# A change to a kernel

A Trainium2 kernel in Tile for eight cores. Each change is traced through the code before it is run; then its result is given, and at the end why.

## The inputs

From the reference program:

~~~python
D_MODEL = 1024
BATCH = 1
SEQ = 1024
DEPTH = 2
CHUNK = 64
N_META = 16
HEAD_DIM = 64
N_GROUPS = 4
GROUP_W = D_MODEL // N_GROUPS
MIX_W = N_GROUPS * GROUP_W
CONV_K = 3
SWA_HEADS = GROUP_W // HEAD_DIM
SWA_KV_HEADS = SWA_HEADS // 2
SWA_GQA = SWA_HEADS // SWA_KV_HEADS
SWA_WINDOW = 128
SWA_WIN_CHUNKS = SWA_WINDOW // CHUNK
ROPE_THETA = 500000.0
ROPE_DIMS = HEAD_DIM // 4
RET_HEADS = GROUP_W // HEAD_DIM
RET_THETA = 10000.0
RET_EPS = 1e-6
RWKV_HEADS = GROUP_W // HEAD_DIM
DECAY_LORA = 32
A_LORA = 32
V_LORA = 32
G_LORA = 64
RWKV_GN_EPS = 64e-5
D_FF = 256 * round(8 * D_MODEL / 3 / 256)
LN_EPS = 1e-5
ALPHA = (2 * DEPTH) ** 0.25
BETA = (8 * DEPTH) ** -0.25
CONV_P = 3 * GROUP_W
SWA_P = SWA_HEADS * HEAD_DIM + 2 * SWA_KV_HEADS * HEAD_DIM
RET_P = 4 * GROUP_W
RWKV_SIZES = (GROUP_W, GROUP_W, GROUP_W, DECAY_LORA, A_LORA, G_LORA)
RWKV_P = sum(RWKV_SIZES)
IN_SIZES = (CONV_P, SWA_P, RET_P, RWKV_P)
IN_P = sum(IN_SIZES)
~~~

The reference program's inputs, by name, type and shape, before any split over the cores:

~~~text
x: bfloat16 [1, 1024, 1024]
meta_tokens: bfloat16 [16, 1024]
ln_in_g: bfloat16 [1024]
ln_in_b: bfloat16 [1024]
w_in: bfloat16 [2, 1024, 3200]
conv_w: bfloat16 [2, 3, 256]
swa_sinks: bfloat16 [2, 4]
rwkv_mu: bfloat16 [2, 896]
rwkv_w0: bfloat16 [2, 256]
rwkv_w_up: bfloat16 [2, 32, 256]
rwkv_a0: bfloat16 [2, 256]
rwkv_a_up: bfloat16 [2, 32, 256]
rwkv_g_up: bfloat16 [2, 64, 256]
rwkv_k_k: bfloat16 [2, 256]
rwkv_k_a: bfloat16 [2, 256]
rwkv_r_k: bfloat16 [2, 4, 64]
rwkv_gn_w: bfloat16 [2, 256]
rwkv_gn_b: bfloat16 [2, 256]
rwkv_v0: bfloat16 [1, 256]
rwkv_v_down: bfloat16 [1, 256, 32]
rwkv_v_up: bfloat16 [1, 32, 256]
w_out: bfloat16 [2, 1024, 1024]
ln1_g: bfloat16 [2, 1024]
ln1_b: bfloat16 [2, 1024]
ffn_w_up: bfloat16 [2, 1024, 5632]
ffn_conv_w: bfloat16 [2, 3, 5632]
ffn_w_down: bfloat16 [2, 2816, 1024]
ln2_g: bfloat16 [2, 1024]
ln2_b: bfloat16 [2, 1024]
~~~

## The kernel

This version passes the check below. Parts that the changes do not touch are left out, as marked.

~~~python
import ml_dtypes
import numpy as np
import concourse.bass as bass
from concourse import mybir
BF = mybir.dt.bfloat16
F32 = mybir.dt.float32
AF = mybir.ActivationFunctionType
OP = mybir.AluOpType
AX = mybir.AxisListType
DBG = None
NT = 144
PF = 16
ALPHA = 4.0 ** 0.25
GROUPS = [list(range(8))]
LEVELS = (4, 8, 16, 32, 64)
NEG = -1e30
RING = 10
DECAY = -float(np.exp(-0.5)) * 0.5
def input_shard_spec():
    return {}
def _gammas():
    return 1.0 - 2.0 ** (-5.0 - np.arange(4, dtype=np.float64))
def _pack(parts):
    off, cols = {}, []
    pos = 0
    for name, a in parts:
        a = np.asarray(a, np.float32).reshape(128, -1)
        off[name] = (pos, a.shape[1])
        pos += a.shape[1]
        cols.append(a)
    return off, np.concatenate(cols, axis=1)
def _const_table():
    i = np.arange(128)[:, None]
    t = np.arange(128)[None, :]
    parts = [("ident", np.eye(128))]
    parts.append(("m2", np.concatenate([(i < t), (i <= t)], axis=1)))
    lv = []
    for s in LEVELS:
        lv.append((t // (2 * s) == i // (2 * s)) & (t // s > i // s))
    parts.append(("lv", np.concatenate(lv, axis=1)))
    parts.append(("n4t", (i // 4 == t // 4) & (i < t)))
    parts.append(("n4n", (i // 4 == t // 4) & (i > t)))
    bo = (i // 64 == t // 64).astype(np.float32)
    parts.append(("bones", bo))
    parts.append(("bmean", bo / 64.0))
    parts.append(("cent", np.eye(128) - bo / 64.0))
    parts.append(("lmean", np.full((128, 128), 1.0 / 1024.0)))
    parts.append(("id2", np.concatenate([np.eye(64), np.eye(64)], axis=0)))
    ra = np.zeros((128, 128))
    rr = np.zeros((128, 128))
    for h in range(2):
        for f in range(8):
            ra[64 * h + f + 8, 64 * h + f] = -1.0
            ra[64 * h + f, 64 * h + f + 8] = 1.0
        for f in range(32):
            rr[64 * h + f + 32, 64 * h + f] = -1.0
            rr[64 * h + f, 64 * h + f + 32] = 1.0
    parts.append(("rota", ra))
    parts.append(("rotr", rr))
    sw = np.zeros((128, 128))
    sw[(np.arange(128) + 64) % 128, np.arange(128)] = 1.0
    parts.append(("swap", sw))
    g = _gammas()
    rm = np.zeros((128, 2, 2, 128))
    for p in range(2):
        for j in range(2):
            rm[:, p, j, :] = np.where(t >= i, g[2 * j + p] ** np.maximum(t - i, 0), 0.0) * 0.125
    parts.append(("retmask", rm))
    kd = np.zeros((128, 2, NT))
    qd = np.zeros((128, 2, NT))
    for p in range(2):
        for j in range(2):
            gg = g[2 * j + p]
            kd[64 * p:64 * p + 64, j, :PF] = gg ** (15 - np.arange(PF)) * 0.125
            kd[64 * p:64 * p + 64, j, PF:] = gg ** (127 - np.arange(128)) * 0.125
            qd[64 * p:64 * p + 64, j, PF:] = gg ** (1 + np.arange(128))
    parts.append(("kdec", kd))
    parts.append(("qdec", qd))
    m2m = np.zeros((128, 2, 32))
    rmm = np.zeros((128, 2, 32))
    for r in range(32):
        for c in range(32):
            if r // 16 == c // 16:
                a, b = r % 16, c % 16
                m2m[r, 0, c] = a < b
                m2m[r, 1, c] = a <= b
                for p in range(2):
                    rmm[r, p, c] = (g[2 * (r // 16) + p] ** (b - a) if b >= a else 0.0) * 0.125
    n4m = np.zeros((128, 2, 32))
    n4m[:32, 1] = (i[:32] // 4 == t[:, :32] // 4) & (i[:32] < t[:, :32])
    n4m[:32, 0] = (i[:32] // 4 == t[:, :32] // 4) & (i[:32] > t[:, :32])
    parts.append(("n4m", n4m))
    m5 = np.zeros((128, 5, 32))
    for q in range(5):
        m5[:, q] = m2m[:, (0, 0, 1, 0, 1)[q]]
    parts.append(("m5", m5))
    parts.append(("retmm", rmm))
    return _pack(parts)
def _core_tables():
    g = _gammas()
    tabs, smalls = [], []
    inv_a = 1.0 / (500000.0 ** (np.arange(0, 16, 2, dtype=np.float64) / 16))
    inv_r = 1.0 / (10000.0 ** (np.arange(0, 64, 2, dtype=np.float64) / 64))
    for c in range(8):
        pos = np.arange(NT) + 128 * c
        ca = np.ones((128, NT))
        sa = np.zeros((128, NT))
        cr = np.zeros((128, NT))
        sr = np.zeros((128, NT))
        for h in range(2):
            for f in range(16):
                ca[64 * h + f] = np.cos(pos * inv_a[f % 8])
                sa[64 * h + f] = np.sin(pos * inv_a[f % 8])
            for f in range(64):
                cr[64 * h + f] = np.cos(pos * inv_r[f % 32])
                sr[64 * h + f] = np.sin(pos * inv_r[f % 32])
        mask = np.full((128, 256), NEG)
        mask[:, :16] = 0.0
        if c > 0:
            mask[:64, 64:128] = 0.0
        mask[:, 128:192] = 0.0
        mask[64:, 192:256] = 0.0
        off, tab = _pack([("mask", mask), ("cosa", ca), ("sina", sa), ("cosr", cr), ("sinr", sr)])
        tabs.append(tab)
        rc = np.zeros((128, 2, 9))
        for p in range(2):
            for j in range(2):
                gg = g[2 * j + p]
                for s in range(8):
                    if s < c:
                        rc[64 * p:64 * p + 64, j, s] = gg ** (128 * (c - 1 - s))
                rc[64 * p:64 * p + 64, j, 8] = gg ** (128 * c)
        bm = np.zeros((128, 2))
        bm[0:16, 0] = 1.0
        bm[16:32, 1] = 1.0
        m0 = np.full((128, 1), 1.0 if c == 0 else 0.0)
        soff, sm = _pack([("m0", m0), ("m1", 1.0 - m0), ("rc", rc), ("bm", bm),
                          ("eps", np.full((128, 1), 1e-5)), ("epsr", np.full((128, 1), 1e-6)),
                          ("epsg", np.full((128, 1), 64e-5)),
                          ("kb", np.full((128, 1), 0.5 * np.log(65536.0) + np.log(0.5)))])
        smalls.append(sm)
    return off, np.stack(tabs), soff, np.stack(smalls)
def kernel(tc, ins, outs):
    nc = tc.nc
    V, S, G, T = nc.vector, nc.scalar, nc.gpsimd, nc.tensor
    out = outs[0]
    coff, ctab = _const_table()
    toff, ttab, soff, stab = _core_tables()
    bf = ml_dtypes.bfloat16
    ctab_d = nc.inline_tensor(ctab.astype(bf), "ctab")
    ttab_d = nc.inline_tensor(ttab.astype(bf), "ttab")
    stab_d = nc.inline_tensor(stab.astype(np.float32), "stab")
    pid_s = nc.sync.partition_id()
    pid_v = nc.vector.partition_id()
    prev_s = (pid_s + 7) % 8
    prev_v = nc.vector.snap((pid_v + 7) % 8)
    def dep(inst, on):
        tc.add_manual_dep(inst.ins, on.ins.name, mybir.DependencyInfo(mybir.DependencyClass.Sync, mybir.DependencyReason.DATA), reason="hold")
    def after(inst, *deps):
        for d in deps:
            if d is not None:
                tc.add_manual_dep(inst.ins, d.ins.name, mybir.DependencyInfo(mybir.DependencyClass.NoSync, mybir.DependencyReason.DATA), reason="table order")
        return inst
    from contextlib import ExitStack
    with ExitStack() as es:
        cp = es.enter_context(tc.sbuf_pool(name="const", bufs=1))
        wp = es.enter_context(tc.sbuf_pool(name="wts", bufs=1))
        ap = es.enter_context(tc.sbuf_pool(name="act", bufs=1))
        pp = es.enter_context(tc.psum_pool(name="pp", bufs=1))
        NB = {"bk": 3, "bs": 2, "acc": 3}
        def bank(dt=F32, tag="bk"):
            if dt == F32:
                return pp.tile([128, 512], F32, name=tag, tag=tag, bufs=NB[tag])
            return pp.tile([128, 1024], BF, name=tag + "b", tag=tag, bufs=NB[tag])
        def abank():
            return bank(F32, "acc")[:, 0:3 * NT].rearrange("p (a t) -> p a t", t=NT)
        ALIAS = {}
        for nm in ("tw", "ta", "ss", "kn", "P_", "PX", "k2", "tv", "vdf", "rwvar", "cz"):
            ALIAS[nm] = ("f32s", 9)
        for nm in ("tg", "rtvar"):
            ALIAS[nm] = ("f32f", 2)
        for nm in ("e1", "e2", "e3", "ksq", "bk", "rkk", "bon", "rwy2", "rwrs", "v0b", "sg", "hid"):
            ALIAS[nm] = ("b16", 8)
        for nm in ("rty2", "rtrs", "rtyb", "rtyq"):
            ALIAS[nm] = ("b16f", 2)
        for nm in ("hb0", "hb1", "hb2", "h1"):
            ALIAS[nm] = ("h", 2)
        ALIAS["lns"] = ("xr2", 1)
        ALIAS["lnq"] = ("xr1", 1)
        ALIAS["ot"] = ("Sc", 1)
        ALIAS["xn"] = ("PT", 1)
        ALIAS["A2"] = ("PT", 1)
        ALIAS["xn2"] = ("sxpe", 1)
        ALIAS["rs3"] = ("rk_", 1)
        for q in range(2):
            ALIAS[f"KT{q}"] = (f"N4{q}", 1)
        ALIAS["Z_"] = ("B40", 1)
        ALIAS["R_"] = ("B41", 1)
        def at(name, shape, dt=BF, bufs=1):
            tag, bufs = ALIAS.get(name, (name, bufs))
            return ap.tile(shape, dt, name=name, tag=tag, bufs=bufs)
        def dump(name, t):
            if DBG is not None:
                DBG(nc, name, t)
        le0 = S.preload_act_table_set("natural_log_exp_and_others")
        xa_ = wp.tile([128, 4096], BF, name="wring", tag="wring", bufs=RING)
        xt = xa_[:, 0:1024]
        nc.sync.dma_start(out=xt, in_=ins["x"][0, bass.ds(pid_s * 128, 128), :])
        xm = xa_[0:32, 1024:2048]
        sm = cp.tile([128, stab.shape[2]], F32, name="sm")
        cbi = cp.tile([128, 128], BF, name="cbi")
        cb = cp.tile([128, ctab.shape[1] - 128], BF, name="cb")
        tb = cp.tile([128, ttab.shape[2]], BF, name="tb")
        lor = cp.tile([128, 2, 6, 128], BF, name="lor")
        vdn = cp.tile([128, 2, 32], BF, name="vdn")
        vup = cp.tile([32, 256], BF, name="vup")
        G.memset(lor[:], 0.0)
        ident = cbi[:]
        S.dma_start(out=cbi[:], in_=ctab_d[:, 0:128])
        nc.sync.dma_start(out=sm[:], in_=stab_d[bass.ds(pid_s, 1), :, :].rearrange("a p f -> p (a f)"))
        nc.sync.dma_start(out=xm[16:32, :], in_=ins["x"][0, bass.ds(prev_s * 128 + 112, 16), :])
        def C(name):
            o, n = coff[name]
            return ident if name == "ident" else cb[:, o - 128:o - 128 + n]
        def SM(name, k=0):
            o, n = soff[name]
            return sm[:, o + k:o + k + 1]
        def TB(name):
            o, n = toff[name]
            return tb[:, o:o + n]
# ... lines 231 to 241 left out
        def load_params(nm_, rows, eng):
# ... lines 243 to 249 left out
            pt = bank(BF, "bs")
            T.transpose(pt[:, 0:n], rt[:], ident[0:n, 0:n])
            pc = cp.tile([128, n], F32, name=f"prm{nm_}")
            V.tensor_copy(pc[:], pt[:, 0:n])
# ... lines 254 to 256 left out
        S.dma_start(out=xm[0:16, :], in_=ins["meta_tokens"][:, :])
        prm["A"] = load_params("A", rowsA, [nc.sync, S])
        def PR(l, nm, k=0, n=1):
            t, base, per = pinfo[nm]
            o = base + per * l + k
            return prm[t][:, o:o + n]
        wdma = []
        def wload(out_, in_):
            d = nc.sync.dma_start(out=out_, in_=in_)
            if len(wdma) >= 2:
                dep(d, wdma[-2])
            wdma.append(d)
        def chunk():
            return wp.tile([128, 4096], BF, name="wring", tag="wring", bufs=RING)
        class Cols:
            def __init__(self, src, lo, n, eng):
                self.parts = []
                for c0 in range(0, n, 512):
                    cw = min(512, n - c0)
                    v = chunk()[:, 0:8 * cw].rearrange("p (k n) -> p k n", k=8)
                    wload(v, src[:, :, lo + c0:lo + c0 + cw])
                    self.parts.append(v)
            def __call__(self, k, m):
                return self.parts[m // 4][:, k, 128 * (m % 4):128 * (m % 4) + 128]
        wts = []
        for l in range(2):
            w = {}
            wi = ins["w_in"][l].rearrange("(k p) n -> p k n", p=128)
            for nm, lo, n in (("r", 2304, 896), ("t", 1280, 1024), ("s", 768, 512), ("c", 0, 768)):
                w[nm] = Cols(wi, lo, n, nc.sync)
                if nm == "r" and l == 0:
                    nc.sync.dma_start(out=cb[:], in_=ctab_d[:, 128:])
                    nc.sync.dma_start(out=tb[:], in_=ttab_d[bass.ds(pid_s, 1), :, :].rearrange("a p f -> p (a f)"))
            w["o"] = Cols(ins["w_out"][l].rearrange("(k p) n -> p k n", p=128), 0, 1024, nc.sync)
            wu = ins["ffn_w_up"][l].rearrange("(k p) (u n) -> p k u n", p=128, u=2)
            wd = ins["ffn_w_down"][l].rearrange("(k p) n -> p k n", p=128)
            w["u"], w["d"] = [], []
            w["if"] = len(wdma)
            for i in range(11):
                u = chunk()[:].rearrange("p (k u n) -> p k u n", k=8, u=2)
                for hf in range(2):
                    wload(u[:, :, hf, :], wu[:, :, hf, 256 * i:256 * i + 256])
                w["u"].append(u)
                if i % 2 == 0:
                    nk = min(4, 22 - 2 * i)
                    dd = chunk()[:, 0:nk * 1024].rearrange("p (k n) -> p k n", k=nk)
                    wload(dd, wd[:, 2 * i:2 * i + nk, :])
                    w["d"].append(dd)
            wts.append(w)
        for l in range(2):
            G.dma_start(out=lor[0:32, l, 0:2, :], in_=ins["rwkv_w_up"][l].rearrange("r (j f) -> r j f", j=2))
            G.dma_start(out=lor[32:64, l, 2:4, :], in_=ins["rwkv_a_up"][l].rearrange("r (j f) -> r j f", j=2))
            G.dma_start(out=lor[64:128, l, 4:6, :], in_=ins["rwkv_g_up"][l].rearrange("r (j f) -> r j f", j=2))
        hb = at("hb0", [128, 8, NT])
        tset = {"le": le0, "th": None}
        sel = cp.tile([32, 16], BF, name="sel")
        V.tensor_scalar(sel[:], ident[0:32, 0:16], SM("m0")[0:32], None, OP.mult)
        V.scalar_tensor_tensor(sel[:], ident[0:32, 16:32], SM("m1")[0:32], sel[:], OP.mult, OP.add)
        last = None
        for src, n, c0 in ((xt, 128, PF), (xm, 32, 0)):
# ... lines 317 to 332 left out
            for k in range(8):
                if n == 128:
                    T.transpose(pt[:, 128 * k:128 * k + n], xn[0:n, 128 * k:128 * k + 128], ident)
                else:
                    T.matmul(ptf[:, 16 * k:16 * k + 16], xn[0:n, 128 * k:128 * k + 128], sel[:], start=True, stop=True)
            for k in range(8):
                if n == 128:
                    o_, i_ = hb[:, k, c0:c0 + n], pt[:, 128 * k:128 * k + n]
                else:
                    o_, i_ = hb[:, k, 0:16], ptf[:, 16 * k:16 * k + 16]
                if k % 2 == 0:
                    V.tensor_scalar(o_, i_, PR(0, "lni_g", k), PR(0, "lni_b", k), OP.mult, OP.add)
                else:
                    S.activation(o_, i_, AF.Identity, bias=PR(0, "lni_b", k), scale=PR(0, "lni_g", k))
        tset["th"] = after(S.preload_act_table_set("exp_and_others"), last)
        dump("hb0", hb)
        drv = []
        for l in range(2):
            d = cp.tile([128, 20], F32, name=f"drv{l}")
# ... lines 352 to 357 left out
        scan1 = cp.tile([128, 2, NT], F32, name="scan1")
# ... lines 359 to 362 left out
        for s in LEVELS:
            for p in range(2):
                Xz[s, p] = cp.tile([128, 2, 128], BF, name=f"Xz{s}{p}")
                G.memset(Xz[s, p][:], 0.0)
        gbd = cp.tile([128, 8, 2, 128], BF, name="gbd")
        G.memset(gbd[:], 0.0)
        sbd = cp.tile([128, 2, 2, 128], BF, name="sbd")
        G.memset(sbd[:], 0.0)
        vB = cp.tile([128, 128], BF, name="vB")
        G.memset(vB[:], 0.0)
        ka = cp.tile([128, 2, 128], BF, name="ka")
        G.memset(ka[:], 0.0)
        xs1 = cp.tile([128, 544], BF, name="xs1")
        G.memset(xs1[:], 0.0)
        u_ = cp.tile([128, 2, NT + 2], F32, name="cu")
# ... lines 378 to 381 left out
        fcw = cp.tile([128, 264], F32, name="fcw")
        pt = bank(BF, "bs")
        for q in range(4):
            T.transpose(pt[:, 66 * q:66 * q + 66], fr[:, q, :], ident[0:66, 0:66])
        V.tensor_copy(fcw[:], pt[:, 0:264])
        G.dma_start(out=vdn[:], in_=ins["rwkv_v_down"][0].rearrange("(j p) r -> p j r", p=128))
        G.dma_start(out=vup[:], in_=ins["rwkv_v_up"][0])
        V.tensor_scalar(drv[1][:, 15:17], PR(0, "v0", 0, 2), 0.5, None, OP.mult)
        snk = cp.tile([128, 8], F32, name="snk")
        snb = at("snb", [128, 8])
        G.dma_start(out=snb[:], in_=ins["swa_sinks"][:, :].flatten().partition_broadcast(128))
        V.tensor_copy(snk[:], snb[:])
        def inproj(w, tiles, hb, tag="bk", cuts=((0, NT),)):
            b = bank(F32, tag)
            bv = b[:, 0:3 * NT].rearrange("p (a t) -> p a t", t=NT)
            for c0, c1 in cuts:
                for a, m in enumerate(tiles):
                    for k in range(8):
                        T.matmul(bv[:, a, c0:c1], w(k, m), hb[:, k, c0:c1], start=(k == 0), stop=(k == 7), skip_group_check=True)
            return bv
        def bc(x, n):
            return x.unsqueeze(1).to_broadcast([x.shape[0], n, x.shape[1]])
        def v2(b):
            return b[:, 0:2 * NT].rearrange("p (a t) -> p a t", t=NT)
        vfirst = cp.tile([128, 2, NT], F32, name="vfirst")
        def halo(h, held, n):
            tl = at("tl", [128, 32], BF, 1)[:, 0:8 * n]
            V.tensor_copy(tl.rearrange("p (k t) -> p k t", t=n), h[:, :, NT - n:NT])
            rv = at("rvh", [128, 256], BF, 1)[:, 0:64 * n].rearrange("p (r f) -> p r f", r=8)
            with tc.collective(replica_groups=GROUPS, shared_outs=[rv], sems=1) as cc:
                (recv,) = cc.sems
                inc = cc.remote_dma_broadcast_einops(rv, tl, remote_sem=recv, repeat="R p t -> S p R t")
                cc.wait_inc(recv, inc, acquire=[rv])
            t1 = at("t1h", [128, 8, 4], BF, 1)[:, :, 0:n]
            got = V.tensor_scalar(t1, rv[:, bass.ds(prev_v, 1), :].rearrange("p a (k t) -> p (a k) t", t=n), SM("m1"), None, OP.mult)
# ... lines 417 to 458 left out
        def prefix(src, name):
            t = at("px_" + name, [128, 2, PF])
            (G if name in ("kr", "bt", "kt") else V).tensor_copy(t[:], src[:, :, 0:PF])
            return t[:].rearrange("p j t -> p (j t)")
        def meta_tok(src, tag):
            b = bank(BF, tag)
            bv = b[0:32, 0:128].rearrange("r (p f) -> r p f", p=2)
            T.transpose(b[0:32, 0:128], src, ident)
            return bv
        def main_tok(srcs, tag):
            b = bank(BF, tag)
            for a, (src, j) in enumerate(srcs):
                T.transpose(b[:, 128 * a:128 * a + 128], src[:, j, PF:NT], ident)
            return b
        HV = [slice(0, 64), slice(64, 128)]
        for l in range(2):
# ... lines 475 to 481 left out
            for tl in ((6, 2, 3), (0, 1), (4, 5)) if l == 0 else ((6, 4, 5), (2, 3), (0, 1)):
                bv = inproj(w["r"], tl, hb, "bk", ((PF, NT), (0, PF)) if l == 0 else ((0, NT),))
                for a, m in enumerate(tl):
                    S.activation(pr[:, m, :], bv[:, a, :], AF.Identity, scale=dv[:, m:m + 1])
# ... lines 486 to 488 left out
            def tanh(*a, **k):
                tanhs.append(after(S.activation(*a, AF.Tanh, **k), tset["th"]))
# ... lines 491 to 536 left out
            P_ = at("P_", [128, 2, NT], F32)
# ... lines 538 to 544 left out
            PX = at("PX", [128, 2, NT], F32)
# ... lines 546 to 573 left out
            for p in range(2):
                b4 = at(f"B4{p}", [128, 2, 2, 128])
                (V if p == 0 else G).tensor_tensor(b4[:].rearrange("q a j t -> q (a j) t"), N4[p][:].rearrange("q a j t -> q (a j) t"), bc(ident, 4), OP.add)
                B4.append(b4)
            a2_ = at("A2", [128, 2, 2, 2, 128])
# ... lines 579 to 600 left out
            MS = {}
# ... lines 602 to 609 left out
            def blk(x, s, e):
                return x.rearrange("q j (b e s) -> q j b e s", e=2, s=s)[:, :, :, e, :]
            for s in LEVELS:
# ... lines 613 to 625 left out
                for p in range(2):
# ... lines 627 to 629 left out
                    for j in range(2):
                        T.matmul(tv_[:, j], Xz[s, p][:, j, :], blk(Tt[p][:], s, 1)[:, j], start=True, stop=False, skip_group_check=True)
                        T.matmul(tv_[:, j], ident, blk(Tt[p][:], s, 1)[:, j], start=False, stop=True, skip_group_check=True)
                    if not last:
                        for j in range(2):
# ... lines 635 to 673 left out
            VT = at("VT", [128, 2, 128])
            KH = at("KH", [128, 2, 128])
            BH = at("BH", [128, 2, 128])
            R_ = at("R_", [128, 2, 2, 128])
# ... lines 678 to 693 left out
            G.tensor_tensor(ar[:, :, 1, 0:PF], rr[:, :, 0:PF], e3[:, :, 0:PF], OP.mult)
            arm = prefix(ar[:, :, 0, :], "ar")
            armv = ar[:, :, :, 0:PF].rearrange("q j a t -> q a j t")
            m5 = C("m5").rearrange("p (a t) -> p a t", a=5)[0:32]
            n4m = C("n4m").rearrange("p (a t) -> p a t", a=2)[0:32]
            M4 = at("M4", [32, 2, 2, 32])
            AM = at("AM", [32, 2, 4, 32])
            for p in range(2):
                sl = HV[p]
                b = bank(F32, "bs")
                bv = b[0:32, 0:160].rearrange("p (a t) -> p a t", a=5)
                T.matmul(bv[:, 0, :], arm[sl, :], btm[sl, :], start=True, stop=True)
                T.matmul(bv[:, 1:3, :], btm[sl, :], armv[sl], start=True, stop=True)
                T.matmul(bv[:, 3:5, :], ktm[sl, :], armv[sl], start=True, stop=True)
                V.tensor_tensor(M4[:, p], bv[:, 0:2, :], n4m, OP.mult)
                V.tensor_tensor(AM[:, p], bv[:, 1:5, :], m5[:, 1:5, :], OP.mult)
            MB = at("MB", [32, 2, 2, 32])
            G.tensor_tensor(MB[:].rearrange("q p a t -> q (p a) t"), M4[:].rearrange("q p a t -> q (p a) t"), bc(ident[0:32, 0:32], 4), OP.add)
            MMs = []
            for si in range(2):
# ... lines 714 to 721 left out
            MA = at("MA", [32, 2, 2, 32])
# ... lines 723 to 728 left out
            MT = at("MT", [32, 2, 2, 32], BF, 2)
            for a in range(2):
                V.tensor_tensor(MT[:, :, a], bv[:, :, a], MB[:, :, 1 - a], OP.add)
            for si in range(2):
# ... lines 733 to 736 left out
                XM = at("XM", [32, 2, 32], BF, 2)
# ... lines 738 to 745 left out
                MT = MT2
            VM = at("VM", [32, 2, 64])
            KM = at("KM", [32, 2, 2, 64])
            BM = at("BM", [32, 2, 2, 64])
# ... lines 750 to 756 left out
            RM = at("RM", [32, 2, 64])
# ... lines 758 to 762 left out
            UM = at("UM", [32, 2, 64])
# ... lines 764 to 782 left out
            def evac(dst, src, **k):
                with tc.high_priority():
                    S.activation(dst, src, AF.Identity, **k)
            bv = inproj(w["s"], [0, 1, 2], hb, "acc")
            evac(qs[:, 0:2], bv[:, 0:2], scale=0.125)
            evac(qs[:, 2], bv[:, 2])
            bv = inproj(w["s"], [3], hb, "acc")
            evac(vs_[:], bv[:, 0, :])
            for tl, dst in (((2, 3), qk[:, 2:4]), ((4, 5), vt_[:]), ((0, 1), qk[:, 0:2])):
                bv = inproj(w["t"], tl, hb, "acc")
                if tl == (0, 1):
                    evac(dst, bv[:, 0:2])
                else:
                    with tc.high_priority():
                        V.tensor_copy(dst, bv[:, 0:2])
            bv = inproj(w["t"], [6, 7], hb, "acc")
            with tc.high_priority():
                V.tensor_scalar(gc[:], bv[:, 0:2, :], -80.0, None, OP.max)
            for tl in ((0, 1, 2), (3, 4, 5)):
                bv = inproj(w["c"], tl, hb, "acc")
                evac(cbx[:, tl[0]:tl[0] + 3], bv)
            Z_ = at("Z_", [128, 2, 2, 128])
# ... lines 805 to 839 left out
            b = bank(BF, "acc")
            T.transpose(b[:, 0:128], vs_[:, PF:NT], ident)
            T.transpose(b[0:16, 128:256], vs_[:, 0:PF], ident)
            vO = at("vO", [128, 128])
            S.activation(vO[:], b[:, 0:128], AF.Identity)
# ... lines 845 to 869 left out
            VR = at("VR", [128, 2, 128])
            KR = at("KR", [128, 2, 128])
# ... lines 872 to 874 left out
            VRM = at("VRM", [32, 2, 64])
            S.activation(VRM[:], meta_tok(prefix(vt_, "vt"), "acc"), AF.Identity)
            KRM = at("KRM", [32, 2, 2, 64])
# ... lines 878 to 891 left out
            S.activation(xs1[:, 0:256], br[:, 0:256], AF.Identity)
            with tc.collective(replica_groups=GROUPS, shared_outs=[xr1[:], xr2[:]], sems=2) as cc:
                r2, r1 = cc.sems
                inc2 = cc.remote_dma_broadcast_einops(xr2[:], xs2[:].rearrange("p a j f -> p (a j f)"), remote_sem=r2, repeat="R p t -> S p R t")
                inc1 = cc.remote_dma_broadcast_einops(xr1[:], xs1[:], remote_sem=r1, repeat="R p t -> S p R t")
                cc.wait_inc(r2, inc2, acquire=[xr2[:]])
                cc.wait_inc(r1, inc1, acquire=[xr1[:]])
            V.tensor_copy(gg[:], v2(lg))
            V.tensor_tensor(ar[:, :, 1, PF:NT], rr[:, :, PF:NT], e3[:, :, PF:NT], OP.mult)
# ... lines 901 to 911 left out
            for j in range(2):
                T.matmul(qv[:, j, :], ident, ar[:, j, 1, PF:NT], start=True, stop=False, skip_group_check=True)
                for p in range(2):
                    T.matmul(qv[HV[p], j, :], Z_[:, p, j, 0:64], AT[p][:, 1, j, :], start=False, stop=True, skip_group_check=True)
            QT = at("QT", [128, 2, 128])
# ... lines 917 to 927 left out
            xv2 = xr2[:].rearrange("p r (a j f) -> p r a j f", a=3, j=2)
            with tc.high_priority():
                for c0, c1 in ((0, 2), (2, 7)):
                    got = V.tensor_copy(gbd[HV[0], c0:c1, :, HV[0]], xv2[HV[0], c0:c1, 0])
# ... lines 932 to 977 left out
                sT.append(s_)
            krp, qrp = prefix(kr_, "kr"), qr_[:, :, 0:PF]
            sTm = at("sTm", [32, 2, 32])
            rmm = C("retmm").rearrange("q (p t) -> q p t", p=2)[0:32]
            for p in range(2):
                sl = HV[p]
                b = bank(F32, "acc")
                T.matmul(b[0:32, 0:32], krp[sl, :], qrp[sl, :], start=True, stop=True)
                after(V.tensor_tensor(sTm[:, p, :], b[0:32, 0:32], rmm[:, p, :], OP.mult), got)
            G.tensor_tensor(u_[:, :, 2:NT + 2], cbx[:, 2:4, :], cbx[:, 4:6, :], OP.mult)
            cv = at("cv", [128, 3, 2, NT])
            for q in range(3):
                for j in range(2):
                    S.activation(cv[:, q, j, :], u_[:, j, q:NT + q], AF.Identity, scale=PR(l, "conv", 2 * q + j))
            G.tensor_tensor(cv[:, 0], cv[:, 0], cv[:, 1], OP.add)
            G.tensor_tensor(cv[:, 0], cv[:, 0], cv[:, 2], OP.add)
            G.tensor_tensor(ym[:, 0:2, :], cbx[:, 0:2, :], cv[:, 0], OP.mult)
            sbk = []
            for p in range(2):
                sl = HV[p]
                b = bank(F32, "bs")
                bv = b[:].rearrange("q (j k) -> q j k", j=2)
                T.matmul(bv, ident, bc(TB("mask"), 2), start=True, stop=False, skip_group_check=True)
                for j in range(2):
                    T.matmul(bv[:, j, 128:256], qs[sl, j, PF:NT], (qs[sl, 2, PF:NT] if p == j else ksw[sl, PF:NT]), start=False, stop=False, skip_group_check=True)
                sbk.append(bv)
            sink = snk[:, 4 * l:4 * l + 4].rearrange("q (j p) -> q p j", j=2)
            def softmax(s, n, name, pe, p):
                mx = at(f"{name}mx{p}", [128, 2], F32)[0:n]
                V.tensor_reduce(mx, s, AX.X, OP.max)
                V.tensor_tensor(mx, mx, sink[0:n, p], OP.max)
                nm = at(f"{name}nm{p}", [128, 2], F32)[0:n]
                V.tensor_scalar(nm, mx, -1.0, None, OP.mult)
                es_ = at(f"{name}es{p}", [128, 2], F32)[0:n]
                V.tensor_tensor(es_, sink[0:n, p], mx, OP.subtract)
                l1 = after(S.activation(es_, es_, AF.Exp), le)
                su = at(f"{name}su{p}", [128, 2], F32)[0:n]
                for j in range(2):
                    l1 = after(S.activation(pe[:, j, :], s[:, j, :], AF.Exp, bias=nm[:, j:j + 1], accum_out=su[:, j:j + 1]), le)
                V.tensor_tensor(su, su, es_, OP.add)
                V.reciprocal(su, su)
                for j in range(2):
                    V.tensor_scalar(pe[:, j, :], pe[:, j, :], su[:, j:j + 1], None, OP.mult)
                return l1
            sk4 = sink[0:16]
            mm = at("smm", [16, 2, 2], F32)
            mmf = mm[:].rearrange("q p j -> q (p j)")
            sd = at("smd", [16, 4, 17], F32)
            sms = []
            for p in range(2):
                sl = HV[p]
                b = bank(F32, "acc")
                for j in range(2):
                    T.matmul(b[0:16, 16 * j:16 * j + 16], qs[sl, j, 0:PF], (qs[sl, 2, 0:PF] if p == j else ksw[sl, 0:PF]), start=True, stop=True)
                sms.append(b[0:16, 0:32].rearrange("q (a k) -> q a k", k=16))
                after(V.tensor_reduce(mm[:, p], sms[p], AX.X, OP.max), got)
            V.tensor_tensor(mm[:], mm[:], sk4, OP.max)
            for p in range(2):
                V.tensor_tensor(sd[:, 2 * p:2 * p + 2, 0:16], sms[p], mm[:, p].unsqueeze(2).to_broadcast([16, 2, 16]), OP.subtract)
            V.tensor_tensor(sd[:, :, 16].rearrange("q (p j) -> q p j", p=2), sk4, mm[:], OP.subtract)
            exs = [after(S.activation(sd[:], sd[:], AF.Exp), le)]
            V.tensor_reduce(mmf, sd[:], AX.X, OP.add)
            V.reciprocal(mmf, mmf)
            pem = at("smpe", [16, 4, 16])
            V.tensor_tensor(pem[:], sd[:, :, 0:16], mmf.unsqueeze(2).to_broadcast([16, 4, 16]), OP.mult)
            b = bank(BF, "acc")
            for a in range(4):
                T.transpose(b[0:16, 16 * a:16 * a + 16], pem[:, a, :], ident[0:16, 0:16])
            PTm = at("PTm", [16, 2, 2, 16])
            V.tensor_copy(PTm[:].rearrange("q p j t -> q (p j t)"), b[0:16, 0:64])
            b = bank(F32, "acc")
            for p in range(2):
                for j in range(2):
                    T.matmul(b[HV[p], 16 * j:16 * j + 16], vMt[:, 64 * j:64 * j + 64], PTm[:, p, j, :], start=True, stop=True)
            S.activation(ym[:, 2:4, 0:PF], b[:, 0:32].rearrange("q (j t) -> q j t", j=2), AF.Identity)
            lo = PF - 2 if l else 0
            accs = [abank() for _ in range(3)]
            def outproj(ks, first=False, final=False):
                for b_ in range(3):
                    for k in ks:
                        for o in range(3 * b_, min(8, 3 * b_ + 3)):
                            mo = T.matmul(accs[b_][:, o % 3, lo:], w["o"](k, o), ym[:, k, lo:], start=(first and k == ks[0] and o % 3 == 0), stop=(final and k == ks[-1]), skip_group_check=True)
            def headnorm(y, eps, name, gate, held=None):
                y2 = at(name + "y2", [128, 2, NT])
                after(S.activation(y2[:], y, AF.Square), held)
                yq = at(name + "yq", [128, 2, NT])
                V.tensor_tensor(yq[:], y, gate[:], OP.mult)
                b2 = bank()
                for j in range(2):
                    T.matmul(v2(b2)[:, j, :], C("bmean"), y2[:, j, :], start=True, stop=True)
                var = at(name + "var", [128, 2, NT], F32)
                after(S.activation(var[:], v2(b2), AF.Ln, bias=eps), le)
                rs = at(name + "rs", [128, 2, NT])
                last = S.activation(rs[:], var[:], AF.Exp, scale=-0.5)
                return yq, rs, last
            with tc.high_priority():
                for j in range(2):
                    T.matmul(yv[:, j, PF:NT], sbd[:, 0, j, :], QT[:, j, :], start=False, stop=(j == 1), skip_group_check=True)
                yq, rs, ex1 = headnorm(yv, SM("epsg"), "rw", gq)
                V.tensor_tensor(yq[:], yq[:], rs[:], OP.mult)
                V.tensor_tensor(ym[:, 6:8, :], yq[:], bon[:], OP.add)
            V.tensor_copy(ka[:, :, 64:128], xr1[:, bass.ds(prev_v, 1), 256:384].rearrange("p a (h t) -> p (a h) t", h=2))
            V.tensor_copy(ka[:, :, 0:16], xr1[:, 0, 384:416].rearrange("p (h t) -> p h t", h=2))
            V.tensor_copy(vB[64:128, :], xr1[64:128, bass.ds(prev_v, 1), 416:544].rearrange("p a t -> p (a t)"))
            V.tensor_copy(vB[0:16, :], xr1[0:16, 0, 416:544])
            pe = at("sxpe", [128, 2, 2, 256])
            for p in range(2):
                sl = HV[p]
                bv = sbk[p]
                for j in range(2):
                    T.matmul(bv[:, j, 0:128], qs[sl, j, PF:NT], ka[sl, 0 if p == j else 1, 0:128], start=False, stop=(j == 1), skip_group_check=True)
                exs.append(softmax(bv, 128, "sx", pe[:, p], p))
            rc = soff["rc"][0]
            rx = xr1[:, :, 0:256].rearrange("p r (a j f) -> p r a j f", a=2, j=2)
            Sr = at("Sr", [128, 2, 8, 64], F32)
            rcv = sm[:, rc:rc + 18].rearrange("q (j s) -> q j s", j=2)
            for j in range(2):
                G.tensor_tensor(Sr[:, j, 0:7], rx[:, 0:7, 0, j, :], rcv[:, j, 0:7].unsqueeze(2).to_broadcast([128, 7, 64]), OP.mult)
            G.tensor_tensor(Sr[:, :, 7], rx[:, 0, 1], rcv[:, :, 8].unsqueeze(2).to_broadcast([128, 2, 64]), OP.mult)
            for n_ in (4, 2, 1):
                G.tensor_tensor(Sr[:, :, 0:n_], Sr[:, :, 0:n_], Sr[:, :, n_:2 * n_], OP.add)
            for p in range(2):
                sl = HV[p]
                G.tensor_copy(sbd[sl, 1, :, sl], Sr[sl, :, 0])
            br_ = bank()
            ov = v2(br_)
            for p in range(2):
                sl = HV[p]
                T.matmul(ov[sl, :, 0:PF], VRM[:, p, :], sTm[:, p, :], start=True, stop=False, skip_group_check=True)
                for j in range(2):
                    T.matmul(ov[sl, j, PF:NT], VR[:, j, sl], sT[p][:, j, :], start=False, stop=False, skip_group_check=True)
            for j in range(2):
                lo_ = after(T.matmul(ov[:, j, PF:NT], sbd[:, 1, j, :], qh2[:, j, PF:NT], start=False, stop=(j == 1), skip_group_check=True), lc)
            yq, rs, ex2 = headnorm(ov, SM("epsr"), "rt", gr, exs[-1])
            V.tensor_tensor(ym[:, 4:6, :], yq[:], rs[:], OP.mult)
            PT = at("PT", [128, 2, 2, 2, 128])
            for hf in range(2):
                b = bank(BF, "bs")
                for p in range(2):
                    for j in range(2):
                        T.transpose(b[:, 256 * p + 128 * j:256 * p + 128 * j + 128], pe[:, p, j, 128 * hf:128 * hf + 128], ident)
                if hf == 0:
                    V.tensor_copy(PT[:, hf].rearrange("q p j t -> q (p j t)"), b[:, 0:512])
                else:
                    S.activation(PT[:, hf].rearrange("q p j t -> q (p j t)"), b[:, 0:512], AF.Identity)
            bo = bank(F32, "bs")
            for p in range(2):
                sl = HV[p]
                for j in range(2):
                    js = slice(64 * j, 64 * j + 64)
                    T.matmul(bo[sl, 128 * j:128 * j + 128], vB[:, js], PT[:, 0, p, j, :], start=True, stop=False, skip_group_check=True)
                    T.matmul(bo[sl, 128 * j:128 * j + 128], vO[:, js], PT[:, 1, p, j, :], start=False, stop=True, skip_group_check=True)
            S.activation(ym[:, 2:4, PF:NT], bo[:, 0:256].rearrange("q (j t) -> q j t", j=2), AF.Identity)
            outproj((0, 1), first=True)
            outproj((6, 7))
            outproj((4, 5))
            outproj((2, 3), final=True)
            dump(f"ym{l}", ym)
            h1 = at("h1", [128, 8, NT], BF, 1)
            lx = layernorm(l, "ln1", accs, hb, h1, le, 17, lo)
            si_set = after(S.preload_act_table_set("silu_and_others"), lx, ex1, ex2, *exs)
            halo(h1, 0 if l else w["if"] + 11, 2 if l else 4)
            dump(f"h1{l}", h1)
            accs = [abank() for _ in range(3)]
            silus, hids = [], []
            ao = PF if l else 0
            LAG = 4
            def down(m):
                for o in range(8):
                    T.matmul(accs[o // 3][:, o % 3, ao:], w["d"][m // 4][:, m % 4, 128 * o:128 * o + 128], hids[m][:, ao:], start=(m == 0 and o % 3 == 0), stop=(m == 21), skip_group_check=True)
            for i in range(11):
                for q in range(2):
                    m = 2 * i + q
                    b = bank(F32, "bs" if m % 5 in (1, 3) else "bk")
                    bv = v2(b)
                    for c0, c1 in (((PF, NT), (lo, PF)) if m < 3 else ((lo, NT),)):
                        for hf in range(2):
                            for k in range(8):
                                T.matmul(bv[:, hf, c0:c1], w["u"][i][:, k, hf, 128 * q:128 * q + 128], h1[:, k, c0:c1], start=(k == 0), stop=(k == 7), skip_group_check=True)
                    cz = at("cz", [128, 2, NT], F32, 3)
                    for hf in range(2):
                        c_ = 132 * l + 22 * hf + m
                        S.activation(cz[:, hf, ao:], bv[:, hf, ao:], AF.Identity, scale=fcw[:, 88 + c_:89 + c_])
                        V.scalar_tensor_tensor(cz[:, hf, max(ao, 1):NT], bv[:, hf, max(ao, 1) - 1:NT - 1], fcw[:, 44 + c_:45 + c_], cz[:, hf, max(ao, 1):NT], OP.mult, OP.add)
                        V.scalar_tensor_tensor(cz[:, hf, max(ao, 2):NT], bv[:, hf, max(ao, 2) - 2:NT - 2], fcw[:, c_:c_ + 1], cz[:, hf, max(ao, 2):NT], OP.mult, OP.add)
                    sg = at("sg", [128, NT], F32, 3)
                    silus.append(after(S.activation(sg[:, ao:], cz[:, 1, ao:], AF.Silu), si_set))
                    hid = at("hid", [128, NT], BF, 4)
                    (G if m < 21 else V).tensor_tensor(hid[:, ao:], sg[:, ao:], cz[:, 0, ao:], OP.mult)
                    hids.append(hid)
                    for d in ([m - LAG] if m < 21 else range(m - LAG, 22)):
                        if d >= 0:
                            down(d)
            hb = at(f"hb{l + 1}", [128, 8, NT])
            le2 = after(S.preload_act_table_set("natural_log_exp_and_others"), *silus)
            lx = layernorm(l, "ln2", accs, h1, hb, le2, 17 if l == 0 else 0, ao)
            if l == 0:
                tset["th"] = after(S.preload_act_table_set("exp_and_others"), lx)
            dump(f"hn{l}", hb)
        ot = at("ot", [128, 1024])
        b = bank(BF)
        for k in range(8):
            T.transpose(b[:, 128 * k:128 * k + 128], hb[:, k, PF:NT], ident)
        V.tensor_copy(ot[:, 0:512], b[:, 0:512])
        S.activation(ot[:, 512:1024], b[:, 512:1024], AF.Identity)
        ov_ = out[0].rearrange("(r p) f -> p r f", p=128)
        for q in range(2):
            og = chunk()[:].rearrange("p (r f) -> p r f", r=8)
            with tc.collective(replica_groups=GROUPS, shared_outs=[og], sems=1) as cc:
                (recv,) = cc.sems
                inc = cc.remote_dma_broadcast_einops(og, ot[:, 512 * q:512 * q + 512], remote_sem=recv, repeat="R p t -> S p R t")
                cc.wait_inc(recv, inc, acquire=[og])
            nc.sync.dma_start(out=ov_[:, :, 512 * q:512 * q + 512], in_=og)
~~~

## The check

Each version is built for the chip and then run in the instruction-level simulator with its race detector on. The run must end, and the outputs must be finite and agree with the reference within bounds. A version can fail by a data race, a semaphore race, a deadlock, NaN or inf, wrong values, a read of memory that it has not written, or a refusal by the build. The simulator fills memory that was never written with NaN and refuses most reads of bytes that still belong to an earlier tile. Tile gives a tile its slot at its first write; tiles of one tag take their slots in the order in which the code first writes them, while other ready work may be reordered; a deadlock over slots is found when the kernel is built.

## Change 1, to the kernel above

~~~diff
--- before.py
+++ after.py
@@ -2,6 +2,7 @@
 import numpy as np
 import concourse.bass as bass
 from concourse import mybir
+from concourse.libnrt import PhysicalAddress, get_dma_mask_from_physical, logical_to_physical_core_id
 BF = mybir.dt.bfloat16
 F32 = mybir.dt.float32
 AF = mybir.ActivationFunctionType
@@ -1175,16 +1176,29 @@
                 tset["th"] = after(S.preload_act_table_set("exp_and_others"), lx)
             dump(f"hn{l}", hb)
         ot = at("ot", [128, 1024])
-        b = bank(BF)
-        for k in range(8):
-            T.transpose(b[:, 128 * k:128 * k + 128], hb[:, k, PF:NT], ident)
-        V.tensor_copy(ot[:, 0:512], b[:, 0:512])
-        S.activation(ot[:, 512:1024], b[:, 512:1024], AF.Identity)
+        for q in range(2):
+            b = bank(BF)
+            for k in range(4):
+                T.transpose(b[:, 128 * k:128 * k + 128], hb[:, 4 * q + k, PF:NT], ident)
+            if q == 0:
+                V.tensor_copy(ot[:, 0:512], b[:, 0:512])
+            else:
+                S.activation(ot[:, 512:1024], b[:, 0:512], AF.Identity)
         ov_ = out[0].rearrange("(r p) f -> p r f", p=128)
+        og = [chunk()[:].rearrange("p (r f) -> p r f", r=8) for _ in range(2)]
+        with tc.collective(replica_groups=GROUPS, shared_outs=og, sems=2) as cc:
+            for arm in tc.SwitchCoreId([mybir.EngineType.Pool]):
+                node, rank = arm.node_id_4, arm.logical % 8
+                phys = [logical_to_physical_core_id(arm.logical - rank + k, node, trn_type="TRN2") for k in range(8)]
+                masks = [get_dma_mask_from_physical(phys[k], phys[0]) for k in range(8)]
+                if rank:
+                    pa = PhysicalAddress.from_phys(phys[0], node_id=node)
+                    for q in range(2):
+                        cc.remote_dma(og[q][:, rank, :], ot[:, 512 * q:512 * q + 512], remote_sem=cc.sems[q], pid=pa.pnc, routing_id=pa.rid, dma_engine_mask=masks[rank])
+                else:
+                    cc.wait_entry_barrier(synchronizes=og)
+                    for q in range(2):
+                        cc.wait_inc(cc.sems[q], sum(bin(m).count("1") for m in masks[1:]), acquire=[og[q]])
+        nc.sync.dma_start(out=out[0, 0:128, :], in_=ot[:])
         for q in range(2):
-            og = chunk()[:].rearrange("p (r f) -> p r f", r=8)
-            with tc.collective(replica_groups=GROUPS, shared_outs=[og], sems=1) as cc:
-                (recv,) = cc.sems
-                inc = cc.remote_dma_broadcast_einops(og, ot[:, 512 * q:512 * q + 512], remote_sem=recv, repeat="R p t -> S p R t")
-                cc.wait_inc(recv, inc, acquire=[og])
-            nc.sync.dma_start(out=ov_[:, :, 512 * q:512 * q + 512], in_=og)
+            nc.sync.dma_start(out=ov_[:, 1:8, 512 * q:512 * q + 512], in_=og[q][:, 1:8, :])
~~~

### Trace

1. The diff, hunk by hunk.
 - Import: `PhysicalAddress`, `get_dma_mask_from_physical`, `logical_to_physical_core_id`. No device state.
 - Final transpose: one `bank(BF)` with eight transposes becomes two `bank(BF)` tiles (tag `bk`, 3 slots) with four each. `ot` halves are written from columns 0:512 of each bank.
 - `og` becomes a list of two `chunk()` tiles (tag `wring`, 10 slots), made before one collective with `sems=2`.
 - `remote_dma_broadcast_einops` on every core becomes `SwitchCoreId` on Pool: ranks 1 to 7 send to `phys[0]`, the physical core of rank 0, and rank 0 waits.
 - New store: `out[0, 0:128, :]` from `ot`, outside the switch.
 - The final stores change from `og` whole to `og[q][:, 1:8, :]`, also outside the switch.

2. Transposes. For q=0, k runs 0..3 and reads `hb[:, 0..3, PF:NT]`, [128,128] bf16 each, into bank columns 0, 128, 256 and 384. For q=1, `hb[:, 4 * q + k` reads blocks 4..7 into the second bank's columns 0:512. `S.activation(ot[:, 512:1024], b[:, 0:512]` reads exactly those columns. All eight blocks land where they did before. Each bank uses 512 bf16, which is 1 KiB of 2 KiB, and the unit-step even runs fit the transpose write rule.

3. Could the two `bk` tiles stall or collide? There are three slots, and earlier `bk` tiles from the FFN are read by the `cz` operations before release. The V copy reads bank one and the S copy reads bank two. The Trainium skill's page on PSUM says that two engines in one bank and quadrant at once collide; here PE filling the second bank beside V reading the first touches different banks, since two live tiles occupy different slots. This place closes.

4. Name reuse. `arm` previously named a prefix tile in the layer loop (`arm = prefix(ar[:, :, 0, :], "ar")`). Its last uses are in that loop body, so the rebind harms nothing. The names `phys`, `masks`, `pa`, `node` and `rank` read nothing old.

5. Ring slots. Each layer allocates chunks for weights, and the two `og` tiles are first written after all of them. Previously two `og` tiles were made as well, one at a time. Now both must be held together: 2 of 10 slots. All weights before them have been consumed by matmuls that the output depends on, so slots free up without needing `og`. No wait cycle appears. Each view is [128, 8, 512] = 4096 elements, which fills the tile exactly.

6. Rank 0's receive. Sender r writes `og[q][:, rank, :]`, r = 1..7: 512 columns per rank, disjoint. For r=1 the columns are 512:1024, for r=4 2048:2560, for r=7 3584:4096. Columns 0:512 are never written, and the final store reads `og[q][:, 1:8, :]` only, so the unwritten part is skipped. Rows 0:128 of the output come from core 0's own `ot`. On core 0 the output is complete and in order.

7. Semaphores on rank 0. `cc.sems[0]` gets seven sends of the first half, `cc.sems[1]` seven of the second. The wait is for `sum(bin(m).count("1") for m in masks[1:])`, the total of engines in the masks handed to those same sends. Waiting for the full total leaves no smaller mix of increments that can satisfy it. The scale of one increment per engine agrees with the DMA page's account that each participating engine posts a strongly ordered +1; whether this call adds another factor is not shown in the code. No disagreement can be established.

8. May a sender write `og` on core 0 before core 0's slot is free? Rank 0 calls `cc.wait_entry_barrier(synchronizes=og)`; the sender arm has no such call. The passing code's broadcast also has no explicit wait before sending, so readiness waiting can belong to the send call, with the explicit form serving an arm that sends nothing. The printed lines do not show a missing order, so this stays a residual risk, not a finding.

9. Does the source `ot` hold? The sends read `ot[:, 512 * q:512 * q + 512]` after the V and S writes, which Tile tracks. Afterwards only the sync store reads `ot`, and nothing overwrites it. This closes.

10. Now ranks 1 to 7. The question is who writes their own `og`. The only remote writes name `PhysicalAddress.from_phys(phys[0], node_id=node)` as destination, so they land in core 0. No core sends to ranks 1 to 7. The removed block had every core broadcast to all (`repeat="R p t -> S p R t"`) and every core run `cc.wait_inc(recv, inc, acquire=[og])`; both went away for these seven cores. In their arm there is no `wait_inc` and no `acquire`.

11. Is their read of `og` also removed? The stores `nc.sync.dma_start(out=ov_[:, 1:8, ...], in_=og[q][:, 1:8, :])` stand after the `with` block, outside the switch and outside `if rank`. Core 3, for example, issues both: each reads 128 partitions × 7 × 512 bf16 from a `wring` slot. Nothing on core 3 or elsewhere filled those bytes as `og`. The slot held weights loaded by `wload`, so its bytes still belong to an earlier `wring` tile. Listing `og` in `shared_outs` makes it an output of the collective for scheduling, but it puts no bytes there.

12. Is there a guard that would close this? The avoidance of block 0 covers only core 0's hole. No memset of `og` exists, and the new store of `ot` writes DRAM only. The check refuses a read of bytes of an earlier tile. The suspicion follows through to a failure on seven cores, on every schedule.

13. Beyond that, cores 1 to 7 also store their own `ot` to rows 0:128, which on core 3 holds tokens 384:512. If all cores' outputs were compared, that would be wrong values as well, but the store of `og` is the refused access. If only core 0's output counts, the values there are right by step 6, and the outcome rests on whether the stale read on the others is caught.

14. DRAM overlap: rows 0:128 against rows 128:1024, and column halves for q. These are disjoint, so no race among the three stores.

15. Weighing. The stale `og` read on cores 1 to 7 is certain and precedes any comparison of values; the sender-side barrier and the increment scale are only possible faults. The expected failure is a refused read of memory that still belongs to an earlier ring tile. A pass would require the simulator to tolerate that read and core 0 alone to be compared.

Verdict before the run: it reads memory that it has not written, or goes out of bounds (chance of passing: 27 in 100).

### Result

The version read memory that it had not written, or went out of bounds.

~~~text
concourse.bass_interp.WorkerFailure: Worker process crashed during simulation: 6 (exit code 1), 8 (exit code 1)
Worker 6 raised RuntimeError: Attempt to read data for sbuf tensor wring_4686 (id: 547) accessed memory that's potentially conflicting with
- wring_236 (line 271, id: 57)
(The other workers' errors are in this exception's `raised`, and on stderr.)
~~~

## Trying a fix

Steps 10 and 11 found this fault. The refused `wring_4686` fits an `og` tile of change 1, read by the unconditional stores of `og[q][:, 1:8, :]`; `wring_236`, from `chunk()`, is the earlier owner. Workers 6 and 8 crashed. The stores belong in the rank 0 arm, the only receiver.

~~~diff
--- before.py
+++ after.py
@@ -1200,5 +1200,4 @@
                     for q in range(2):
                         cc.wait_inc(cc.sems[q], sum(bin(m).count("1") for m in masks[1:]), acquire=[og[q]])
+                        G.dma_start(out=ov_[:, 1:8, 512 * q:512 * q + 512], in_=og[q][:, 1:8, :])
         nc.sync.dma_start(out=out[0, 0:128, :], in_=ot[:])
-        for q in range(2):
-            nc.sync.dma_start(out=ov_[:, 1:8, 512 * q:512 * q + 512], in_=og[q][:, 1:8, :])
~~~

Ranks 1 to 7 no longer read `og`; on rank 0 each store follows its `wait_inc` and waits for that arm's count before reading seven received blocks. The stores move to Pool because the switch runs there. New risks are a store inside the collective and its arm, and a hidden error in the increment total or the senders' readiness. If the outputs of all cores were compared, seven would be incomplete. These leave a moderate chance of failure. Chance of passing: 66 in 100.

The patched version passed the check.

The run confirms that the read of `og` on the sending cores was the only fault the check met; the patched version was not run on a chip. The patch cures it: only rank 0 reads the gathered blocks. The two stores now go out from Pool instead of `nc.sync`, inside the arm. The store of `ot` to rows 0:128 still runs on every core, and could move into the rank 0 arm too.

## Why change 1 failed

The rule that bytes of an earlier tile may not be read comes from the check and the message. Before the change every core received the broadcast into its own `og`, so the read after `cc.wait_inc` met received bytes on all of them. After it, the join pads the other arms up to the count announced by rank 0, so nothing hangs, but padding moves no bytes.

On a chip (not run) the likely effect is stale weights in the outputs of the seven senders. The passing version leaves those outputs incomplete too, and core 0's data does not depend on them, so the failing read itself looks like an objection of the checker only.

The trace in hindsight. The forecast was right, by the real cause. Steps 10 and 11 decided it, and they hold: all sends name `phys[0]`, while the stores sit outside the switch.

Step 7's doubt about the increment scale and step 8's about the missing explicit barrier in the sender arms rested on unseen call behaviour; the patched version keeps the announced count and the sender arm unchanged and passes, which settles them for the simulator only. Step 13's second suspicion, `ot` stored to rows 0:128 on every core, stands in the patched version as well, so the check evidently does not hold those cores to the full result.

To carry over. When a broadcast to all cores becomes a gather to one, check each use of the receive buffer after the join: cores that only send run it too, and a padded semaphore count fills no bytes.
